# A change to a kernel

A Trainium2 kernel in Tile. Each change is traced through the code before it is run; then its result is given, and at the end why.

## The inputs

From the reference program:

~~~python
D_MODEL = 1024
BATCH = 1
SEQ = 1024
DEPTH = 2
GRID_W = 64
CTX_LEN = 256
N_MIXERS = 2
EPS = 1e-6
CHUNK = 128
A_WIDTH = 2 * D_MODEL
A_GROUPS = 8
A_GROUP_DIM = A_WIDTH // A_GROUPS
HEAD_DIM = 64
N_HEADS = D_MODEL // HEAD_DIM
N_KV_HEADS = 4
Q_PER_KV = N_HEADS // N_KV_HEADS
WINDOW = 128
BLOCK = 128
ROPE_THETA = 10000.0
N_FREQ = HEAD_DIM // 4
QKV_DIM = (N_HEADS + 2 * N_KV_HEADS) * HEAD_DIM
FFN_DIM = 2816
CONV_W = 3
N_LAYERS_A = (DEPTH + 1) // 2
N_LAYERS_B = DEPTH // 2
kernel_name = "hybrid_gmlp_swa_convglu_dit"
_drawn_inputs = setup_inputs
def setup_inputs(seed: int = 0) -> dict:
    key = jax.random.key(seed)
    ks = jax.random.split(key, 24)
    n = lambda k, shape: jax.random.normal(k, shape, jnp.float32)
    D, E, F = D_MODEL, A_WIDTH, FFN_DIM
    return {
        "x": n(ks[0], (BATCH, SEQ, D)),
        "c": n(ks[1], (BATCH, D)),
        "ctx": n(ks[2], (BATCH, CTX_LEN, D)),
        "c_ctx": n(ks[3], (D,)),
        "ada_w": n(ks[4], (DEPTH, D, 6 * D)) * (0.5 * D ** -0.5),
        "ada_b": n(ks[5], (DEPTH, 6 * D)) * 0.01,
        "norm_g": 1.0 + 0.05 * n(ks[6], (DEPTH, 4, D)),
        "a_w_in": n(ks[7], (N_LAYERS_A, D, 2 * E)) * D ** -0.5,
        "a_ln_g": 1.0 + 0.05 * n(ks[8], (N_LAYERS_A, E)),
        "a_ln_b": 0.02 * n(ks[9], (N_LAYERS_A, E)),
        "a_w_s": n(ks[10], (N_LAYERS_A, A_GROUPS, CHUNK, CHUNK)) * CHUNK ** -0.5,
        "a_b_s": 1.0 + 0.05 * n(ks[11], (N_LAYERS_A, A_GROUPS, CHUNK)),
        "a_w_out": n(ks[12], (N_LAYERS_A, E, D)) * E ** -0.5,
        "b_w_qkv": n(ks[13], (N_LAYERS_B, D, QKV_DIM)) * D ** -0.5,
        "b_b_qkv": 0.02 * n(ks[14], (N_LAYERS_B, QKV_DIM)),
        "b_sink": n(ks[15], (N_LAYERS_B, N_HEADS)),
        "b_w_o": n(ks[16], (N_LAYERS_B, N_HEADS * HEAD_DIM, D)) * (N_HEADS * HEAD_DIM) ** -0.5,
        "f_w_up": n(ks[17], (DEPTH, D, 2 * F)) * D ** -0.5,
        "f_conv_w": n(ks[18], (DEPTH, CONV_W, F)) * CONV_W ** -0.5,
        "f_conv_b": 0.02 * n(ks[19], (DEPTH, F)),
        "f_w_down": n(ks[20], (DEPTH, F, D)) * F ** -0.5,
    }
def setup_inputs(seed=0):
    import zlib
    import numpy as np
    out = dict(_drawn_inputs(seed))
    spreads = {}
    factors = {'a_ln_g': 5.141, 'a_ln_b': 8.0, 'a_b_s': 5.321, 'b_sink': 8.0, 'f_conv_b': 7.998}
    for name, (base, spread) in spreads.items():
        noise = np.random.default_rng([zlib.crc32(name.encode()), seed]).standard_normal(out[name].shape)
        drawn = base * np.exp(spread * noise) if base else spread * noise
        out[name] = __import__('jax').numpy.asarray(drawn.astype(out[name].dtype))
    for name, factor in factors.items():
        out[name] = (out[name] * factor).astype(out[name].dtype)
    return out
~~~

## The kernel

This version passes the check below. Parts that the changes do not touch are left out, as marked.

~~~python
from contextlib import ExitStack
import numpy as np
import concourse.bass as bass
import concourse.tile as tile
from concourse import mybir
from concourse.masks import make_identity
from concourse._compat import with_exitstack
F32 = mybir.dt.float32
F32R = mybir.dt.float32r
AF = mybir.ActivationFunctionType
ALU = mybir.AluOpType
P = 128
D = 1024
KD = D // P
SEQ = 1024
CTX = 256
E = 2048
FFN = 2816
NF = FFN // P
EPS = 1e-6
# ... lines 21 to 31 left out
):
# ... lines 33 to 45 left out
    V, S, G, T = Engine(nc.vector, "V"), Engine(nc.scalar, "S"), Engine(nc.gpsimd, "G"), Engine(nc.tensor, "T")
    Q = Engine(nc.sync, "Q")
    const = ctx.enter_context(tc.tile_pool(name="const", bufs=1))
    sb = ctx.enter_context(tc.tile_pool(name="sb", bufs=1))
    stage_pool = {}
    def open_pool(name, **leads):
        if stage_pool:
            stage_pool.pop("guard").__exit__(None, None, None)
        stage_pool["leads"] = leads
        stage_pool["guard"] = tc.tile_pool(name=name, bufs=1, reuse_waits="tile")
        stage_pool["pool"] = stage_pool["guard"].__enter__()
    open_pool("mix")
    ps = ctx.enter_context(tc.tile_pool(name="ps", bufs=1, space=bass.MemoryType.PSUM))
    dr = ctx.enter_context(tc.tile_pool(name="dr", bufs=1, space=bass.MemoryType.DRAM))
    uid = [0]
    def nm(s):
        uid[0] += 1
        return f"{s}_{uid[0]}"
    def t_raw():
        return sb.tile([P, 1024], F32, name=nm("raw"), tag="raw", bufs=3)
    leads = {"w": 16}
    def sb_lead(tag):
        n = leads.pop(tag, 0)
        if n:
            G.memset(sb.tile([P, n], F32, name=nm("lead"), tag="lead" + tag, bufs=1), 0.0)
    def t_row(dt=F32, shape=(P, 1024)):
        return sb.tile(list(shape), dt, name=nm("row"), tag="row", bufs=10)
    def t_edged(n):
        return sb.tile([P, 1088], F32, name=nm("row"), tag="row", bufs=10)[:, 0:n]
    def lead(tag):
        n = stage_pool["leads"].pop(tag, 0)
        if n:
            G.memset(stage_pool["pool"].tile([P, n], F32, name=nm("lead"), tag="lead" + tag, bufs=1), 0.0)
    def t_tmp(shape=(P, 640), dt=F32):
        return stage_pool["pool"].tile(list(shape), dt, name=nm("tmp"), tag="tmp", bufs=8)
    def t_big(shape, dt=F32R):
        lead("big")
        return stage_pool["pool"].tile(list(shape), dt, name=nm("big"), tag="big", bufs=8)
    def t_act(shape=(P, 2, 640), dt=F32R):
        lead("act")
        return stage_pool["pool"].tile(list(shape), dt, name=nm("act"), tag="act", bufs=6)
    def t_y(shape=(P, 5, 1024), dt=F32):
        lead("y")
        return stage_pool["pool"].tile(list(shape), dt, name=nm("y"), tag="y", bufs=1)
    def t_acc():
        return stage_pool["pool"].tile([P, 1024], F32, name=nm("acc"), tag="acc", bufs=2)
    def t_gate():
        return sb.tile([P, 1024], F32, name=nm("gate"), tag="gate", bufs=2)
    def t_sm(w=2):
        return sb.tile([P, w], F32, name=nm("sm"), tag="sm", bufs=24)
    def t_w(tag, dt=F32R, shape=(P, 1024)):
        sb_lead("w")
        return sb.tile(list(shape), dt, name=nm(tag), tag=tag, bufs=4)
    def psA(shape=(P, 2, 512)):
        return ps.tile(list(shape), F32, name=nm("psA"), tag="psA", bufs=2)
    def psB(shape=(P, 512)):
        return ps.tile(list(shape), F32, name=nm("psB"), tag="psB", bufs=4)
    def wsplit(dview, a):
        raw = t_raw()
        Q.dma_start(raw.rearrange("p (a b) -> p a b", a=a), dview)
        hi, lo = t_w("wh"), t_w("wl")
# ... lines 107 to 114 left out
        T.matmul(p, wh, xh, start=first, stop=False)
        T.matmul(p, wh, xl, start=False, stop=False)
        T.matmul(p, wl, xh, start=False, stop=last)
# ... lines 118 to 128 left out
        T.transpose(out=p[:, :R], in_=rows[:R, :], identity=ident[:R, :R])
# ... lines 130 to 139 left out
    mhalf = const.tile([P, 1], F32, name="mhalf")
# ... lines 141 to 153 left out
    def finish_cols(l, m, s, p, ks):
        dst = mod_cols(l, m, s)[:, ks]
        V.tensor_tensor(out=dst, in0=p, in1=abcols[:, 48 * l + 8 * m:48 * l + 8 * m + 8][:, ks], op=ALU.add)
# ... lines 157 to 160 left out
    def ada_sums(l, m, streams, accs, space=None):
        for k in range(KD):
            raw = (space or t_raw)()
            Q.dma_start(raw, ada_w[l, k * P:(k + 1) * P, m * D:(m + 1) * D])
            for s, acc in zip(streams, accs):
                cc = ccols[:, 8 * s + k:8 * s + k + 1]
                if k == 0:
                    ins = V.tensor_scalar(out=acc, in0=raw, scalar1=cc, scalar2=None, op0=ALU.mult)
                else:
                    ins = V.scalar_tensor_tensor(out=acc, in0=raw, scalar=cc, in1=acc, op0=ALU.mult, op1=ALU.add)
# ... lines 171 to 173 left out
    def ada_gate(l, m, streams, accs, own):
        bb, ng = t_row(), t_row()
        Q.dma_start(bb, ada_b[l, m * D:(m + 1) * D].partition_broadcast(P))
        Q.dma_start(ng, norm_g[l, 1 if m == 2 else 3].partition_broadcast(P))
        for s, acc in zip(streams, accs):
            g = acc if own else t_gate()
            hi, lo = (t_row(F32R), t_row(F32R)) if own else (t_w("wh"), t_w("wl"))
            S.copy(hi, acc)
            V.tensor_sub(lo, acc, hi)
            if own or l == 1:
                yield
            for h in range(2):
                hs = slice(h * 512, (h + 1) * 512)
                p = (psA if own else psB)((P, 512))
                T.matmul(p, ones_r, hi[:, hs], start=True, stop=False)
                T.matmul(p, ones_r, lo[:, hs], start=False, stop=True)
                V.tensor_tensor(out=g[:, hs], in0=p, in1=bb[:, hs], op=ALU.add)
            V.tensor_tensor(out=g, in0=g, in1=ng, op=ALU.mult)
            gates[(l, m, s)] = g
        yield
    def ada_cols(l, m, streams, accs, wide=False):
        for s, acc in zip(streams, accs):
            if (l, m) == (0, 0):
                p = psB()
                for k in range(KD):
                    T.matmul(p[:, k:k + 1], acc[:, k * P:(k + 1) * P], ones[:, 0:1], start=True, stop=True)
                finish_cols(l, m, s, p[:, 0:KD], slice(0, KD))
                continue
            tot = t_sm(KD)
            pw = psA((P, KD, P)) if wide else None
            for q in range(2):
                p = pw[:, 4 * q:4 * q + 4, :] if wide else psB((P, 4, P))
                for k in range(4):
                    kk = 4 * q + k
                    T.transpose(out=p[:, k, :], in_=acc[:, kk * P:(kk + 1) * P], identity=ident)
                V.tensor_reduce(out=tot[:, 4 * q:4 * q + 4], in_=p, op=ALU.add, axis=mybir.AxisListType.X)
            finish_cols(l, m, s, tot, slice(0, KD))
            if wide:
                yield
        yield
    def ada_steps(l, m, streams, own=False):
        accs = [(t_gate if own else t_acc)() for _ in streams]
        yield from ada_sums(l, m, streams, accs)
        yield from (ada_gate(l, m, streams, accs, own) if m in (2, 5) else ada_cols(l, m, streams, accs))
    gates = {}
    def chain(*gens):
        for g in gens:
            yield from g
    def step(gen, n=1):
        for _ in range(n):
            next(gen, None)
    xs = [None] + [dr.tile([10 * P, D], F32, name=f"xs{i}") for i in range(1, 4)]
    xT = [dr.tile([P, KD, 10 * P], F32, name=f"xT{i}") for i in range(4)]
    vscr = [dr.tile([5 * P, E], F32, name=f"vscr{i}") for i in range(2)]
    qscr = dr.tile([SEQ, 2 * D], F32, name="qscr")
    qraw = dr.tile([3, P, 512], F32, name="qraw")
# ... lines 230 to 235 stand in the diff
        return xs[stage][t * P:(t + 1) * P, :]
    nrst = [0]
    def rstd_of(src, spare=None):
        if spare is None:
            junk = t_tmp((P, 1024), mybir.dt.bfloat16)
        else:
            junk = spare.bitcast(mybir.dt.bfloat16)[:, 0:1024]
        r = rstT[:, nrst[0]:nrst[0] + 1]
        nrst[0] += 1
        ss = t_sm(1)
        S.activation(junk, src, AF.Square, accum_out=ss)
        G.tensor_scalar(out=ss, in0=ss, scalar1=1.0 / D, scalar2=EPS, op0=ALU.mult, op1=ALU.add)
        G.tensor_tensor(out=r, in0=ss, in1=mhalf, op=ALU.pow)
        return r
    def normed(src, dst, spare=None):
        r = rstd_of(src, spare)
        G.tensor_scalar(out=dst, in0=src, scalar1=r, scalar2=0.0, op0=ALU.mult, op1=ALU.add)
    def flip(stage, t, xn, wide=False, mod=None):
        xt = t_row(shape=(P, KD, P))
        pw = psA((P, KD, P)) if wide else None
        pq = [pw[:, 4 * q:4 * q + 4, :] if wide else psB((P, 4, P)) for q in range(2)]
        for k in range(KD):
            T.transpose(out=pq[k // 4][:, k % 4, :], in_=xn[:, k * P:(k + 1) * P], identity=ident)
        for k in range(KD if mod else 0):
            gg, sh = (mod_cols(mod[0], m, 0 if t < 8 else 1)[:, k:k + 1] for m in (mod[1] + 1, mod[1]))
            if k % 2:
                V.tensor_scalar(out=xt[:, k, :], in0=pq[k // 4][:, k % 4, :], scalar1=gg, scalar2=sh,
                                op0=ALU.mult, op1=ALU.add)
            else:
                S.activation(xt[:, k, :], pq[k // 4][:, k % 4, :], AF.Identity, bias=sh, scale=gg)
        for q in range(0 if mod else 2):
            S.copy(xt[:, 4 * q:4 * q + 4, :], pq[q])
        S.dma_start(xT[stage][:, :, t * P:(t + 1) * P], xt)
        return xt
    def hk(hb, z, k):
        if (z, k // 2) not in hb:
            hb[z, k // 2] = t_big((P, 2, 640))
        return hb[z, k // 2][:, k % 2, :]
    def build(hb, stage, l, mi, segs, zeros, W):
        tms = {}
        def load(k):
            tms[k] = t_tmp()
            for a, b in zeros:
                G.memset(tms[k][:, a:b], 0.0)
            for col, tok, n in segs:
                Q.dma_start(tms[k][:, col:col + n], xT[stage][:, k, tok:tok + n])
# ... lines 282 to 284 left out
        for k in range(KD):
            if k + 2 < KD:
                load(k + 2)
            tm = tms.pop(k)
            for col, tok, n in segs:
                s = 0 if tok < SEQ else 1
                V.tensor_scalar(out=tm[:, col:col + n], in0=tm[:, col:col + n],
                                scalar1=mod_cols(l, mi + 1, s)[:, k:k + 1], scalar2=mod_cols(l, mi, s)[:, k:k + 1],
                                op0=ALU.mult, op1=ALU.add)
            S.copy(hk(hb, 0, k)[:, 0:W], tm[:, 0:W])
            V.tensor_sub(hk(hb, 1, k)[:, 0:W], tm[:, 0:W], hk(hb, 0, k)[:, 0:W])
            yield
    def up_cols(p, w, hb, c0, hw, halves=(0, 1)):
        wh, wl = w
        for k in range(KD):
            for i, (a, z) in enumerate(((wh, 0), (wh, 1), (wl, 0))):
                b = hk(hb, z, k)
                for h in halves:
                    T.matmul(p[:, h, :hw], a[:, k, :], b[:, c0 + h * hw:c0 + (h + 1) * hw],
                             start=(k == 0 and i == 0), stop=(k == KD - 1 and i == 2))
    def wo_steps():
        for k in range(KD):
            raw = t_raw()
            Q.dma_start(raw, w_o[0, k * P:(k + 1) * P, :])
            hi, lo = t_row(F32R), t_row(F32R)
# ... lines 310 to 326 left out
    def gated(p, gate, y, part, junk):
        ss = t_sm(1)
        S.activation(junk, p, AF.Square, accum_out=ss)
        tc.keep_in_program_order(V.tensor_tensor(out=y, in0=p, in1=gate, op=ALU.mult))
        G.tensor_scalar(out=ss, in0=ss, scalar1=1.0 / D, scalar2=part, op0=ALU.mult, op1=ALU.add)
        return ss
    def late_norm(stage, t, banks, gate, mod, on_flip, rest=0):
        xr = t_row()
        Q.dma_start(xr, src_row(stage, t))
        y = t_row()
        ss = EPS
        for h in range(2):
            hs = slice(h * 512, (h + 1) * 512)
            ss = gated(banks[h], gate[:, hs], y[:, hs], ss, y.bitcast(mybir.dt.bfloat16)[:, 1024 * h:1024 * h + 512])
        yield 0
        r = t_sm(1)
        G.tensor_tensor(out=r, in0=ss, in1=mhalf, op=ALU.pow)
        V.scalar_tensor_tensor(out=xr, in0=y, scalar=r, in1=xr, op0=ALU.mult, op1=ALU.add)
# ... lines 345 to 347 left out
        for _ in range(1 + rest):
# ... lines 349 to 351 left out
    def post_norm(stage, t, y, gate, on_flip=None, spare=None, mod=None, own=False):
        xr = t_row()
# ... lines 354 to 361 left out
        V.tensor_tensor(out=xr, in0=xr, in1=y, op=ALU.add)
# ... lines 363 to 377 left out
    def down_group(w, f0, nf, acts, joff, y, first, order, last=None, build=iter(()), mids=(), own={}):
# ... lines 379 to 385 left out
        def mms(h, i, fs):
            if (h, i) not in part:
                part[(h, i)] = psB()
            j = joff[i]
            for f in fs:
                wh, wl = get(h, f // 2)
                ah, al = acts[f // 2]
                mm3(part[(h, i)], ah[:, f % 2, j:j + P], al[:, f % 2, j:j + P], wh[:, f % 2, :], wl[:, f % 2, :],
                    f == 0, f == nf - 1)
        def one(h, i, f0=0):
            mms(h, i, range(f0, nf))
            p = part.pop((h, i))
            hs = slice(h * 512, (h + 1) * 512)
# ... lines 399 to 415 left out
        seq = [(h, i) for h in range(2) for i in order]
        if own:
            seq = [(0, i) for i in order[:3]] + [(1, i) for i in order] + [(0, i) for i in order[3:]]
# ... lines 419 to 425 left out
    def finisher(stage, tiles, y, gate, order, on_flip=None, mod=None, own={}):
        def last(i, whole):
# ... lines 428 to 494 left out
    def w_hi(u, nb=0):
        hi, lo = t_w("wh"), t_w("wl")
# ... lines 497 to 499 left out
    def w_lo(u, nb=0):
        raw, hi, lo = raws.pop((nb, u))
# ... lines 502 to 516 left out
    def head_mm(k, part):
        wh, wl = w0[0, k // 2]
# ... lines 519 to 524 left out
        T.transpose(out=p, in_=rows[:R, :], identity=ident[:R, :R])
# ... lines 526 to 540 left out
        V.tensor_scalar(out=xn0[:, i, :], in0=xn0[:, i, :], scalar1=r, scalar2=None, op0=ALU.mult)
# ... lines 542 to 670 left out
    def gmlp(si, hb, tiles, gate, extra, between, pre_last, on_flip=None, head=None, order=(0, 1, 2, 3, 4), mod=None):
# ... lines 672 to 676 left out
        for nb in range(4):
# ... lines 678 to 680 left out
            for u in range(4 if nb or not head else 0):
                wh, wl = nxt
# ... lines 683 to 688 left out
                for k in range(2):
                    kk = 2 * u + k
                    for i in range(5):
                        hs = slice(i * P, (i + 1) * P)
# ... lines 693 to 705 left out
        G.tensor_scalar(out=rs, in0=mv[:, :, 1], scalar1=EPS, scalar2=None, op0=ALU.add)
        G.tensor_tensor(out=rs, in0=rs, in1=mhalf.to_broadcast([P, 5]), op=ALU.pow)
        V.scalar_tensor_tensor(out=nmr, in0=mv[:, :, 0], scalar=-1.0, in1=rs, op0=ALU.mult, op1=ALU.mult)
# ... lines 709 to 730 left out
        def s_part(f, wide=False):
# ... lines 732 to 758 left out
            ah, al = acts[f // 2]
# ... lines 760 to 762 left out
        def group(g, last=None, build=iter(()), mids=(), own={}):
            f0, n = groups[g]
            down_group(w_out[0], f0, n, [acts[m] for m in range(f0 // 2, (f0 + n) // 2)], joff, y, g == 0, order,
                       last, build, mids, own)
        ws = {0: nxt}
# ... lines 768 to 786 left out
    def split_into(dst, src):
        S.copy(dst[0], src)
        V.tensor_sub(dst[1], src, dst[0])
    def weights(l, f, out, plain):
# ... lines 791 to 794 left out
        def pair(*parts):
            hi, lo = t_w("wh"), t_w("wl")
# ... lines 797 to 813 left out
        G.tensor_tensor(out=t1, in0=b12, in1=b11, op=ALU.subtract)
        G.tensor_tensor(out=t3, in0=b22, in1=b12, op=ALU.subtract)
# ... lines 816 to 826 left out
    def lat_ffn(l, stage, n0, halos, gate, between, steady, ctx=None, after=None):
# ... lines 828 to 833 left out
        HL = {}
        home = 0
        for n in COMBOS:
            pitch = 512 + 2 * off[n]
            for c in range(2):
                HL[n, c] = []
                for z in range(2):
                    lead_ = (-home - 4 * off[n]) % 256 // 4
                    t = pool.tile([P, lead_ + 2 * pitch], F32R, name=nm("cmb"), tag="cmb%d_%d%s%d" % (l, z, n, c),
                                  bufs=1)
                    home += -(-4 * (lead_ + 2 * pitch) // 32) * 32
                    HL[n, c].append(t[:, lead_:].rearrange("p (k n) -> p k n", k=2))
        keep = pool.tile([P, NF], F32, name=nm("keep"), tag="keep", bufs=1)
        def t_s():
            return pool.tile([P, 512], F32, name=nm("s"), tag="s", bufs=2)
        A21 = [t_row(F32R, (P, 2, 2, 256)) for c in range(2)] if n0 else None
        def combine(g):
            for c in range(2):
                tt = [t_row(shape=(P, 2, 512)) for _ in range(2)]
                for q in range(2):
                    Q.dma_start(tt[q], xT[stage][:, 4 * q + 2 * c:4 * q + 2 * c + 2, g * 512:(g + 1) * 512])
                yield
                (a11, a21), (a12, a22) = [(t[:, :, 0:256], t[:, :, 256:512]) for t in tt]
                uw = [t_row(shape=(P, 2, 2, 256)) for _ in range(2)]
                s1, s2, s3, s4 = [t[:, i] for t in uw for i in range(2)]
                def put(n, src):
                    o = off[n] + g * 256
                    split_into([HL[n, c][z][:, :, o:o + 256] for z in range(2)], src)
                if ctx is not None:
                    lo, hi = (0, 4) if g == 0 else (0, 1)
                    for q in range(2):
                        for kk in range(2):
                            k = 4 * q + 2 * c + kk
                            v = tt[q][:, kk, lo * P:hi * P]
# ... lines 868 to 870 left out
                put("a11", a11)
                yield
                put("a12", a12)
                if n0 and g == 0:
                    split_into([A21[c][:, z] for z in range(2)], a21)
                yield
                put("a22", a22)
                V.tensor_tensor(out=s1, in0=a21, in1=a22, op=ALU.add)
                yield
                put("s1", s1)
                V.tensor_tensor(out=s2, in0=s1, in1=a11, op=ALU.subtract)
                yield
                put("s2", s2)
                V.tensor_tensor(out=s3, in0=a11, in1=a21, op=ALU.subtract)
                yield
                put("s3", s3)
                V.tensor_tensor(out=s4, in0=a12, in1=s2, op=ALU.subtract)
                yield
                put("s4", s4)
                yield
        def edge(xt):
            for q, n in enumerate(("a11", "a12")):
                for c in range(2):
                    both = xt[:, 4 * q + 2 * c:4 * q + 2 * c + 2, 0:1].to_broadcast([P, 2, 2])
                    V.tensor_copy(HL[n, c][0][:, :, 0:2], both)
                    V.tensor_sub(HL[n, c][1][:, :, 0:2], both, HL[n, c][0][:, :, 0:2])
        ahead = {}
        def conv_gate(f, a, N, b, where):
            c = t_row()[:, 0:N]
            S.activation(c, a[:, 1:1 + N], AF.Identity, bias=cb[:, f:f + 1], scale=cw[:, NF + f:NF + f + 1])
            V.scalar_tensor_tensor(out=c, in0=a[:, 0:N], scalar=cw[:, f:f + 1], in1=c, op0=ALU.mult, op1=ALU.add)
            V.scalar_tensor_tensor(out=c, in0=a[:, 2:2 + N], scalar=cw[:, 2 * NF + f:2 * NF + f + 1], in1=c,
                                   op0=ALU.mult, op1=ALU.add)
            def rest():
                S.activation(c, c, AF.Gelu_apprx_tanh)
                cv = c.rearrange("p (h n) -> p h n", n=256) if len(b.shape) == 3 else c
                V.tensor_tensor(out=cv, in0=cv, in1=b, op=ALU.mult)
                Q.dma_start(actd[f, :, where:where + N], c)
            late.append(rest)
# ... lines 910 to 915 stand in the diff
        def next_weights(nxt):
            W = ahead.pop("W")
            if nxt is None:
                return W, iter(())
            ahead["W"] = {}
            return W, weights(l, nxt[0], ahead["W"], nxt[1] in ("plain", "ctx"))
        def up_ctx(f, nxt, fill):
            W, more = next_weights(nxt)
            banks = [psB() for _ in range(2)]
            for bank, names in zip(banks, (("b11", "b21"), ("b12", "b22"))):
                for q in range(2):
                    for k in range(4):
                        wh, wl = (W[names[q]][z][:, k, :] for z in range(2))
                        mm3(bank[:, 0:CTX], wh, wl, cx[0, q][:, k, :], cx[1, q][:, k, :],
                            q == 0 and k == 0, q == 1 and k == 3)
                if bank is banks[0]:
                    a = t_edged(1028)
                    for e in (0, 1 + CTX):
                        G.memset(a[:, e:e + 1], 0.0)
                    S.copy(a[:, 1:1 + CTX], bank[:, 0:CTX])
                step(more)
                step(fill)
            step(more, 9)
            conv_gate(f, a, CTX, banks[1][:, 0:CTX], SEQ)
        def up_plain(f, nxt, fill):
            W, more = next_weights(nxt)
            X, X2, pY = psB(), psB(), psA()
            Y, Y2 = pY[:, 0, :], pY[:, 1, :]
            for pair_, half in ((("b11", "b21"), X), (("b12", "b22"), Y)):
                for q in range(2):
                    for k in range(4):
                        wh, wl = (W[pair_[q]][z][:, k, :] for z in range(2))
                        c, kk = k // 2, k % 2
                        first = HL["a11" if q == 0 else "a12", c]
                        second = [A21[c][:, z] for z in range(2)] if q == 0 else [t[:, :, 0:256] for t in HL["a22", c]]
                        lead = 2 if half is X else 0
                        for out, src, lo, n in ((half[:, 0:256 + lead], first, 2 - lead, 256 + lead),
                                                ((X2 if half is X else Y2)[:, 0:256], second, 0, 256)):
                            st, sp = q == 0 and k == 0, q == 1 and k == 3
                            xh, xl = (t[:, kk, lo:lo + n] for t in src)
                            T.matmul(out, wh, xh, start=st, stop=False, skip_group_check=True)
                            T.matmul(out, wh, xl, start=False, stop=False, skip_group_check=True)
                            T.matmul(out, wl, xh, start=False, stop=sp, skip_group_check=True)
                    step(fill)
                    step(more)
                if half is X:
                    a = t_edged(1028)
                    G.memset(a[:, 0:1], 0.0)
                    S.copy(a[:, 1:257], X[:, 2:258])
                    S.copy(a[:, 513:514], X[:, 1:2])
                    S.copy(a[:, 257:513], X2[:, 0:256])
                    G.tensor_copy(keep[:, f:f + 1], a[:, 512:513])
            step(more, 9)
            conv_gate(f, a, 512, pY[:, :, 0:256], 0)
        def up(f, groups, nxt):
            W, more = next_weights(nxt)
            ng = len(groups)
            n = 256 * ng
            c0 = 256 * groups[0]
            def product(bank, a, b, fresh):
                for k in range(4):
                    wh, wl = (W[b][z][:, k, :] for z in range(2))
                    lo = c0 + off[a]
                    xh, xl = (HL[a, k // 2][z][:, k % 2, lo:lo + n] for z in range(2))
                    out = bank[:, 0:n]
                    T.matmul(out, wh, xh, start=fresh and k == 0, stop=False, skip_group_check=True)
                    T.matmul(out, wh, xl, start=False, stop=False, skip_group_check=True)
                    T.matmul(out, wl, xh, start=False, stop=k == 3, skip_group_check=True)
            N = 512 * ng
            def halves(t):
                return t.rearrange("p (g h n) -> p g h n", h=2, n=256)
            def wide(t):
                return t.rearrange("p (g n) -> p g n", n=256)
            X, Y, Z = psB(), psB(), psB()
            step(more)
            product(X, "a11", "b11", True)
            s1 = t_s()[:, 0:n]
            S.copy(s1, X[:, 0:n])
            product(Y, "s2", "t2", True)
            b = t_row()[:, 0:N]
            b1, b2 = [halves(b)[:, :, h, :] for h in range(2)]
            S.copy(b1, wide(Y[:, 0:n]))
            V.tensor_tensor(out=b1, in0=b1, in1=wide(s1), op=ALU.add)
            run_late()
            product(Z, "s1", "t1", True)
            s5 = t_s()[:, 0:n]
            S.copy(s5, Z[:, 0:n])
# ... lines 1003 to 1008 stand in the diff
            av = halves(a[:, 1:1 + N])
            S.copy(av[:, :, 0, :], wide(X[:, 0:n]))
            if groups[0] == 0:
                G.memset(a[:, 0:1], 0.0)
            else:
# ... lines 1014 to 1019 stand in the diff
            step(more)
            product(Y, "a22", "t4", False)
            V.tensor_tensor(out=av[:, :, 1, :], in0=wide(Y[:, 0:n]), in1=wide(s1), op=ALU.add)
            step(more, 9)
            conv_gate(f, a, N, b, 512 * groups[0])
        halfs = [(f, "g1") for f in range(n0)]
        jobs = [(f, "ctx") for f in range(NF if ctx is not None else 0)] + [(f, "plain") for f in range(n0)]
        for n, f in enumerate(range(n0, NF)):
            jobs.append((f, "full"))
            if n % 3 == 2 and halfs:
                jobs.append(halfs.pop(0))
        ahead["W"] = {} if ctx is None else ctx["W"]
        first = weights(l, jobs[0][0], ahead["W"], True)
        if ctx is not None:
            fill = chain(between, combine(0), combine(1))
        else:
            for _ in combine(0):
                step(between)
            while not halos:
                step(between)
# ... lines 1040 to 1045 stand in the diff
                continue
# ... lines 1047 to 1055 stand in the diff
        ys, sums = {}, []
        KEEP = 5
        if ctx is not None:
            extra = chain(*[sums_of(pool, sums, 1, m, streams)
                            for m, streams in ((0, (0, 1)), (1, (0, 1)), (3, (0,)), (4, (0,)))])
        else:
            extra = iter(())
        def act_hl(k, own):
            raw = t_raw()
            Q.dma_start(raw, actd[k, :, 0:SEQ])
            hl = [t_w("w" + z) if own else pool.tile([P, 1024], F32R, name=nm("a" + z), tag="a" + z, bufs=7 if ctx is None else 6)
                  for z in "hl"]
            split_into(hl, raw)
            return hl
        def finish(t, h, p, part):
            hs = slice(h * 512, (h + 1) * 512)
            junk = pool.tile([P, 512], mybir.dt.bfloat16, name=nm("junk"), tag="junk", bufs=2)
            if h == 0:
                ys[t] = pool.tile([P, 1024], F32, name=nm("y"), tag="y%d" % t, bufs=1)
            return gated(p, gate(t)[:, hs], ys[t][:, hs], part, junk)
        parts, hls = {}, {}
        for h in range(2):
            pair = [psA() for _ in range(2)]
            banks = [pair[i // 2][:, i % 2, :] for i in range(4)] + [psB() for _ in range(4)]
            ws = {}
            def step_(n, i):
                (ah, al), (wh, wl) = hls[ks[n]], ws[n]
                tk = slice(i * P, (i + 1) * P)
                mm3(banks[i], ah[:, tk], al[:, tk], wh, wl, n == 0, n == NF - 1)
            def fetch(n):
                if h == 0 or n >= KEEP:
                    hls[ks[n]] = act_hl(ks[n], h == 0 and n < 2)
                if n % 2 == 0:
                    raw = t_raw()
                    for j in range(2):
                        Q.dma_start(raw[:, j * 512:(j + 1) * 512],
                                    w_down[l][ks[n + j] * P:(ks[n + j] + 1) * P, h * 512:(h + 1) * 512])
                    hi, lo = t_w("wh"), t_w("wl")
                    split_into((hi, lo), raw)
                    for j in range(2):
                        ws[n + j] = hi[:, j * 512:(j + 1) * 512], lo[:, j * 512:(j + 1) * 512]
            nk = NF - (2, 6 if ctx is None else 5)[h]
            if h == 1:
                ks.reverse()
            for n in range(nk):
                fetch(n)
                for i in range(8):
                    step_(n, i)
                if h or n < 14:
                    step(extra, 1 + (n % 4 == 1))
            for n in range(nk, NF):
                fetch(n)
            for i in range(8):
                for n in range(nk, NF):
                    step_(n, i)
                if h == 0:
                    parts[i] = finish(i, 0, banks[i], EPS)
                    continue
                ss = finish(i, 1, banks[i], parts[i])
                if ctx is not None:
                    active.append(lat_tail(stage, i, ys[i], ss))
                    tick()
                    continue
                xr = t_row()
                Q.dma_start(xr[:, 0:1024], src_row(stage, i))
                r = t_sm(1)
                G.tensor_tensor(out=r, in0=ss, in1=mhalf, op=ALU.pow)
                for q in range(2):
                    hs = slice(q * 512, (q + 1) * 512)
                    V.scalar_tensor_tensor(out=xr[:, hs], in0=ys[i][:, hs], scalar=r, in1=xr[:, hs],
                                           op0=ALU.mult, op1=ALU.add)
                    Q.dma_start(out[0, i * P:(i + 1) * P, hs], xr[:, hs])
# ... lines 1128 to 1133 stand in the diff
                            lambda: pool.tile([P, 1024], F32, name=nm("araw"), tag="araw", bufs=2))
        sums.append((m, streams, accs))
    def lat_tail(stage, t, y, ss):
        xr = t_row()
        Q.dma_start(xr, src_row(stage, t))
        r = t_sm(1)
        G.tensor_tensor(out=r, in0=ss, in1=mhalf, op=ALU.pow)
        V.scalar_tensor_tensor(out=xr, in0=y, scalar=r, in1=xr, op0=ALU.mult, op1=ALU.add)
        yield 0
        normed(xr, y, y)
        S.dma_start(xs[stage + 1][t * P:(t + 1) * P, :], xr)
        for _ in range(4):
            yield 0
        flip(stage + 1, t, y, True)
    def ctx_down(l, stage, gate, cols, after):
        banks = [[psB() for h in range(2)] for i in range(2)]
        ac, build_h = {}, None
        def load(k):
            if k >= NF:
                return
            n = min(4, NF - k)
            raw = t_raw()
            Q.dma_start(raw[:, 0:n * CTX].rearrange("p (k c) -> p k c", k=n),
                        actd[k:k + n, :, SEQ:].rearrange("k p c -> p k c"))
            hl = (t_w("wh"), t_w("wl")) if k == 0 else (t_row(F32R), t_row(F32R))
            S.copy(hl[0][:, 0:n * CTX], raw[:, 0:n * CTX])
            V.tensor_sub(hl[1][:, 0:n * CTX], raw[:, 0:n * CTX], hl[0][:, 0:n * CTX])
            ac.update({k + j: [t[:, j * CTX:(j + 1) * CTX] for t in hl] for j in range(n)})
        load(0)
        for k in range(NF):
            if k % 4 == 2:
                load(k + 2)
            raw = t_raw()
            Q.dma_start(raw, w_down[l][k * P:(k + 1) * P, :])
            hi, lo = t_w("wh"), t_w("wl")
            S.copy(hi, raw)
            V.tensor_sub(lo, raw, hi)
            for i in range(2):
                tk = slice(i * P, (i + 1) * P)
                for h in range(2):
                    hs = slice(h * 512, (h + 1) * 512)
                    mm3(banks[i][h], ac[k][0][:, tk], ac[k][1][:, tk], hi[:, hs], lo[:, hs], k == 0, k == NF - 1)
            tick()
            if k >= 2:
                step(cols)
            if build_h is not None:
                step(build_h, k % 2)
            elif not active:
                step(cols, 99)
                build_h = after()
        for i in range(2):
            active.append(late_norm(stage, 8 + i, banks[i], gate(8 + i), None, lambda t, xt: None, 2))
        if build_h is None:
            for _ in flushes(True):
                pass
            step(cols, 99)
            build_h = after()
        tick()
        for _ in build_h:
# ... lines 1193 to 1196 left out
    def flip0():
        xr = {}
# ... lines 1199 to 1214 left out
        for _ in range(9):
# ... lines 1216 to 1250 left out
        G.tensor_tensor(out=w1[:, 0], in0=sv[:, :, 1, :], in1=Sb, op=ALU.mult)
        G.tensor_tensor(out=w1[:, 1], in0=sv[:, :, 0, :], in1=Sb, op=ALU.mult)
        Cc = rp[:, t, o:o + 32].unsqueeze(1).unsqueeze(1).to_broadcast([P, nh, 2, 32])
        V.tensor_tensor(out=dv, in0=sv, in1=Cc, op=ALU.mult)
        V.tensor_tensor(out=dv[:, :, 0, :], in0=dv[:, :, 0, :], in1=w1[:, 0], op=ALU.subtract)
        V.tensor_tensor(out=dv[:, :, 1, :], in0=dv[:, :, 1, :], in1=w1[:, 1], op=ALU.add)
# ... lines 1257 to 1279 left out
        V.tensor_tensor(out=w, in0=w, in1=bqk[:, blk * 512:(blk + 1) * 512], op=ALU.add)
# ... lines 1281 to 1290 left out
        for _ in range(n):
# ... lines 1292 to 1297 left out
    def qkv(hb, tiles, extra, after, park):
        blks = (2, 0, 1)
        nxt = w_rows(w_qkv[0], 0, 2 * 512)
        for bi, blk in enumerate(blks):
# ... lines 1302 to 1304 left out
            for u in range(4):
                wh, wl = nxt
# ... lines 1307 to 1310 left out
                for k in range(2):
                    kk = 2 * u + k
                    for n, i in enumerate(idx):
                        hs = slice(i * P, (i + 1) * P)
# ... lines 1315 to 1395 left out
    G.affine_select(out=mask, in_=mask, compare_op=ALU.is_ge, fill=BIG, base=0,
                    pattern=[[1, 384]], channel_multiplier=-1)
    G.affine_select(out=mask, in_=mask, compare_op=ALU.is_ge, fill=BIG, base=256,
                    pattern=[[-1, 384]], channel_multiplier=1)
# ... lines 1400 to 1403 left out
    V.tensor_scalar(out=nsnk, in0=snk, scalar1=-1.0, scalar2=None, op0=ALU.mult)
    pairs = [(j, g, pr) for j in range(8) for g in range(4) for pr in range(2)]
    HEAD = 2
    def softmax(Pt, mx, es, dn, h0, NK):
        G.tensor_tensor(out=es, in0=snk[:, h0:h0 + 2], in1=mx[:, 0:2], op=ALU.add)
        for h in range(2):
            S.activation(Pt[h][:, 0:NK], Pt[h][:, 0:NK], AF.Exp, bias=mx[:, h:h + 1], scale=-1.0,
                         accum_out=dn[:, h:h + 1])
        S.activation(es, es, AF.Exp)
        G.tensor_tensor(out=dn, in0=dn, in1=es, op=ALU.add)
        G.tensor_tensor(out=dn, in0=dn, in1=mone, op=ALU.pow)
# ... lines 1415 to 1419 left out
    def att_a(j, g, pr):
# ... lines 1421 to 1427 left out
        if merged(j, g, pr):
            for h in range(2):
# ... lines 1430 to 1435 left out
                V.tensor_tensor_reduce(out=Pt[h][:, 0:NK], in0=sl.rearrange("p a b -> p (a b)")[:, 0:NK],
                                       in1=maskw[:, 0:NK], scale=1.0,
                                       scalar=nsnk[:, h0 + h:h0 + h + 1], op0=ALU.add, op1=ALU.min,
                                       accum_out=mx[:, h:h + 1])
# ... lines 1440 to 1450 left out
        for h in range(2):
            V.tensor_tensor_reduce(out=Pt[h][:, 0:NL], in0=sl[:, h, 0:NL], in1=mk_, scale=1.0,
                                   scalar=nsnk[:, h0 + h:h0 + h + 1], op0=ALU.add, op1=ALU.min,
                                   accum_out=mx[:, 2 + h:3 + h])
# ... lines 1455 to 1505 left out
    def o_steps(tiles):
        nt = len(tiles)
        ys = [t_acc() for n in range(nt)]
# ... lines 1509 to 1526 left out
        for h in range(2):
            pacc = psA()
            for k in range(KD):
                load(h * KD + k + 2)
                w, oc = wts.pop(h * KD + k), ocs.pop(h * KD + k)
                for i in range(nt):
                    hs = slice(i * P, (i + 1) * P)
# ... lines 1534 to 1550 left out
        for a, b, lo, n in sched:
# ... lines 1552 to 1587 left out
        tiles = sorted(last_rows)
# ... lines 1589 to 1610 left out
_OUTS = [((1, 1024, 1024), 'float32')]
# ... lines 1612 to 1621 left out
def kernel(**inputs):
# ... lines 1623 to 1631 left out
    for name in _INS + ["rope"]:
        a = data[name]
        arrays[f"in_{name}_dram"] = a
        args.append(nc.dram_tensor(f"in_{name}_dram", a.shape, _mybir.dt.from_np(a.dtype), kind="ExternalInput").ap())
    for i, (shape, dtype) in enumerate(_OUTS):
        dt = _mybir.dt.from_np(_np.dtype(dtype))
        args.append(nc.dram_tensor(f"out_{i}_dram", shape, dt, kind="ExternalOutput").ap())
# ... lines 1639 to 1641 left out
    got = tuple(r.results[0][f"out_{i}_dram"] for i in range(len(_OUTS)))
    return got[0]
~~~

## The check

Each version is built for the chip and then run in the instruction-level simulator with its race detector on. The run must end, and the outputs must be finite and agree with the reference within bounds. A version can fail by a data race, a semaphore race, a deadlock, NaN or inf, wrong values, a read of memory that it has not written, or a refusal by the build. The simulator fills memory that was never written with NaN and refuses most reads of bytes that still belong to an earlier tile. Tile gives a tile its slot at its first write; tiles of one tag take their slots in the order in which the code first writes them, while other ready work may be reordered; a deadlock over slots is found when the kernel is built.

## Change 1, to the kernel above

~~~diff
--- before.py
+++ after.py
@@ -230,6 +230,7 @@
     oscr = dr.tile([P, KD, 2, SEQ], F32, name="oscr")
     actd = dr.tile([NF, P, SEQ + CTX], F32, name="actd")
     woscr = dr.tile([2, KD, P, 2, 512], F32, name="woscr")
+    actc = dr.tile([4, NF // 2, P, 512], F32, name="actc")
     def src_row(stage, t):
         if stage == 0:
             return x_in[0, t * P:(t + 1) * P, :] if t < 8 else ctx_in[0, (t - 8) * P:(t - 7) * P, :]
@@ -910,6 +911,25 @@
             if len(b.shape) == 3 or N < 512:
                 run_late()
         late = []
+        fill_up = [iter(())]
+        def pair_sums(n, f0, f1):
+            r0, r1 = t_row(), t_row()
+            Q.dma_start(r0, actd[f0, :, 0:SEQ])
+            Q.dma_start(r1, actd[f1, :, 0:SEQ])
+            yield
+            a11, a21, a12, a22 = r0[:, 0:512], r0[:, 512:1024], r1[:, 0:512], r1[:, 512:1024]
+            u, w = t_row(), t_row()
+            s1, s2, s3, s4 = u[:, 0:512], u[:, 512:1024], w[:, 0:512], w[:, 512:1024]
+            V.tensor_tensor(out=s1, in0=a21, in1=a22, op=ALU.add)
+            yield
+            V.tensor_tensor(out=s2, in0=s1, in1=a11, op=ALU.subtract)
+            Q.dma_start(actc[0:2, n].rearrange("s p c -> p s c"), u.rearrange("p (s c) -> p s c", s=2))
+            yield
+            V.tensor_tensor(out=s3, in0=a11, in1=a21, op=ALU.subtract)
+            yield
+            V.tensor_tensor(out=s4, in0=a12, in1=s2, op=ALU.subtract)
+            Q.dma_start(actc[2:4, n].rearrange("s p c -> p s c"), w.rearrange("p (s c) -> p s c", s=2))
+            yield
         def run_late():
             while late:
                 late.pop(0)()
@@ -1003,6 +1023,7 @@
             V.tensor_tensor(out=s5, in0=s5, in1=s1, op=ALU.add)
             step(more)
             product(Y, "s3", "t3", False)
+            step(fill_up[0])
             S.copy(b2, wide(Y[:, 0:n]))
             product(X, "a12", "b21", False)
             a = t_edged(1028)
@@ -1014,6 +1035,7 @@
                 G.tensor_copy(a[:, 0:1], keep[:, f:f + 1])
             G.memset(a[:, 1 + N:2 + N], 0.0)
             step(more)
+            step(fill_up[0])
             product(Z, "s4", "b22", False)
             V.tensor_tensor(out=b2, in0=b2, in1=wide(s5), op=ALU.add)
             V.tensor_tensor(out=b1, in0=wide(Z[:, 0:n]), in1=b1, op=ALU.add)
@@ -1040,6 +1062,9 @@
             edge(halos[0])
             step(first, 9)
             fill = chain(between, combine(1))
+        made = [f for f, how in jobs if how in ("full", "g1")]
+        pairs = list(zip(made[0::2], made[1::2]))
+        sums_ = iter(())
         for (f, how), nxt in zip(jobs, jobs[1:] + [None]):
             if how != "full" and how != "g1":
                 (up_ctx if how == "ctx" else up_plain)(f, nxt, fill)
@@ -1047,9 +1072,19 @@
             if fill is not None:
                 step(fill, 100)
                 fill = None
+            if ctx is None:
+                fill_up[0] = sums_
             up(f, [1] if how == "g1" else [0, 1], nxt)
             step(steady)
+            n = made.index(f)
+            if ctx is None and n >= 2 and n % 2 == 0:
+                step(sums_, 9)
+                sums_ = pair_sums(n // 2 - 1, *pairs[n // 2 - 1])
         run_late()
+        if ctx is None:
+            step(sums_, 9)
+            down_blocks(l, stage, gate, pairs, pair_sums(len(pairs) - 1, *pairs[-1]))
+            return
         open_pool("down%d" % l)
         pool = stage_pool["pool"]
         ks = list(range(n0, NF)) + list(range(n0))
@@ -1128,6 +1163,169 @@
         if ctx is not None:
             step(extra, 99)
             ctx_down(l, stage, gate, chain(*[ada_cols(1, m, st, accs, True) for m, st, accs in sums]), after)
+    def down_blocks(l, stage, gate, pairs, rest):
+        open_pool("down%d" % l)
+        pool = stage_pool["pool"]
+        NP = len(pairs)
+        NG = (NP + 1) // 2
+        members = [list(range(2 * g, min(2 * g + 2, NP))) for g in range(NG)]
+        width = [512 * len(m) for m in members]
+        ys = [pool.tile([P, 1024], F32, name=nm("y"), tag="y%d" % t, bufs=1) for t in range(8)]
+        s1 = [pool.tile([P, 512], F32, name=nm("s1"), tag="s1%d" % i, bufs=1) for i in range(4)]
+        r1 = [pool.tile([P, 1024], F32, name=nm("r1"), tag="r1%d" % g, bufs=1) for g in range(NG)]
+        r12 = [pool.tile([P, 1024], F32, name=nm("r12"), tag="r12%d" % g, bufs=1) for g in range(NG)]
+        r22 = [t_row() for _ in range(NG)]
+        def w_part(dst, g, second, h):
+            for j, m in enumerate(members[g]):
+                f = pairs[m][second]
+                Q.dma_start(dst[:, j * 512:(j + 1) * 512], w_down[l][f * P:(f + 1) * P, h * 512:(h + 1) * 512])
+        sides = {"p1": (0, 0), "p2": (1, 0), "p4": (1, 512)}
+        kinds = {"p5": 0, "p6": 1, "p7": 2, "p3": 3}
+        ready = {}
+        def fetch(p, g):
+            n = width[g]
+            raw = t_raw()
+            if p in kinds:
+                a = members[g][0]
+                Q.dma_start(raw[:, 0:n].rearrange("p (k c) -> p k c", c=512),
+                            actc[kinds[p], a:a + len(members[g])].rearrange("k p c -> p k c"))
+            else:
+                second, o = sides[p]
+                for j, m in enumerate(members[g]):
+                    Q.dma_start(raw[:, j * 512:(j + 1) * 512], actd[pairs[m][second], :, o:o + 512])
+            if p == "p1":
+                w_part(r1[g], g, 0, 0)
+                w_part(r12[g], g, 0, 1)
+                w_part(r22[g], g, 1, 1)
+                src = r1[g]
+            elif p == "p6":
+                V.tensor_sub(r1[g][:, 0:n], r12[g][:, 0:n], r1[g][:, 0:n])
+                src = t_row()
+                V.tensor_sub(src[:, 0:n], r22[g][:, 0:n], r1[g][:, 0:n])
+            elif p == "p7":
+                src = t_row()
+                V.tensor_sub(src[:, 0:n], r22[g][:, 0:n], r12[g][:, 0:n])
+            elif p == "p5":
+                src = r1[g]
+            elif p == "p3":
+                src = r22[g]
+            else:
+                src = t_raw()
+                w_part(src, g, 1, 0)
+                if p == "p4":
+                    V.tensor_sub(src[:, 0:n], src[:, 0:n], r22[g][:, 0:n])
+                    V.tensor_tensor(out=src[:, 0:n], in0=src[:, 0:n], in1=r1[g][:, 0:n], op=ALU.add)
+            ops = []
+            for x, tiles in ((raw, [pool.tile([P, 1024], F32R, name=nm("a" + z), tag="a" + z, bufs=3) for z in "hl"]),
+                             (src, [t_w("w" + z) for z in "hl"])):
+                split_into([t[:, 0:n] for t in tiles], x[:, 0:n])
+                ops.append(tiles)
+            ready[p, g] = ops
+        def mms(bank, p, g, js, i, first, last):
+            (ah, al), (wh, wl) = ready[p, g]
+            for j in js:
+                ws = slice(j * 512, (j + 1) * 512)
+                tk = slice(j * 512 + i * P, j * 512 + (i + 1) * P)
+                T.matmul(bank, ah[:, tk], wh[:, ws], start=first, stop=False, skip_group_check=True)
+                T.matmul(bank, ah[:, tk], wl[:, ws], start=False, stop=False, skip_group_check=True)
+                T.matmul(bank, al[:, tk], wh[:, ws], start=False, stop=last and j == js[-1], skip_group_check=True)
+                first = False
+        pa = [psA() for _ in range(2)]
+        A = [pa[i // 2][:, i % 2, :] for i in range(4)]
+        B = {}
+        def after(p):
+            for i in range(4):
+                hi, lo = ys[i], ys[i + 4]
+                if p == "p1":
+                    S.copy(s1[i], A[i])
+                elif p == "p6":
+                    V.tensor_tensor(out=hi[:, 512:1024], in0=B[0][i], in1=s1[i], op=ALU.add)
+                elif p == "p7":
+                    V.tensor_tensor(out=lo[:, 512:1024], in0=B[0][i], in1=s1[i], op=ALU.add)
+                elif p == "p4":
+                    V.tensor_tensor(out=lo[:, 0:512], in0=B[0][i], in1=s1[i], op=ALU.add)
+                elif p == "p5":
+                    V.tensor_tensor(out=lo[:, 512:1024], in0=B[1][i], in1=lo[:, 512:1024], op=ALU.add)
+                elif p == "p3":
+                    V.tensor_tensor(out=hi[:, 512:1024], in0=B[1][i], in1=hi[:, 512:1024], op=ALU.add)
+        def junk(n):
+            return pool.tile([P, 1024], mybir.dt.bfloat16, name=nm("junk"), tag="junk", bufs=2)[:, 0:n]
+        def store(t, xr, q):
+            hs = slice(q * 512, (q + 1) * 512)
+            Q.dma_start(out[0, t * P:(t + 1) * P, hs], xr[:, hs])
+        def whole(t):
+            xr = t_row()
+            Q.dma_start(xr[:, 0:1024], src_row(stage, t))
+            ss, r = t_sm(1), t_sm(1)
+            S.activation(junk(1024), ys[t], AF.Square, accum_out=ss)
+            G.tensor_scalar(out=ss, in0=ss, scalar1=1.0 / D, scalar2=EPS, op0=ALU.mult, op1=ALU.add)
+            G.tensor_tensor(out=r, in0=ss, in1=mhalf, op=ALU.pow)
+            V.scalar_tensor_tensor(out=ys[t], in0=ys[t], scalar=r, in1=gate(t), op0=ALU.mult, op1=ALU.mult)
+            V.tensor_tensor(out=xr, in0=xr, in1=ys[t], op=ALU.add)
+            for q in range(2):
+                store(t, xr, q)
+        parts = {}
+        def half(t):
+            ss = t_sm(1)
+            v = ys[t][:, 512:1024]
+            S.activation(junk(512), v, AF.Square, accum_out=ss)
+            G.tensor_scalar(out=ss, in0=ss, scalar1=1.0 / D, scalar2=EPS, op0=ALU.mult, op1=ALU.add)
+            V.tensor_tensor(out=v, in0=v, in1=gate(t)[:, 512:1024], op=ALU.mult)
+            parts[t] = ss
+        def final(t, bank):
+            xr = t_row()
+            Q.dma_start(xr[:, 0:1024], src_row(stage, t))
+            ss = gated(bank, gate(t)[:, 0:512], ys[t][:, 0:512], parts[t], junk(512))
+            r = t_sm(1)
+            G.tensor_tensor(out=r, in0=ss, in1=mhalf, op=ALU.pow)
+            for q in range(2):
+                hs = slice(q * 512, (q + 1) * 512)
+                V.scalar_tensor_tensor(out=xr[:, hs], in0=ys[t][:, hs], scalar=r, in1=xr[:, hs],
+                                       op0=ALU.mult, op1=ALU.add)
+                store(t, xr, q)
+        seq = []
+        fillers = {"p6": 0, "p7": 1, "p4": 2}
+        for p in ("p1", "p6", "p7", "p4", "p5", "p3"):
+            seq += [(p, g) for g in range(NG)]
+            if p in fillers:
+                seq.append(("p2", fillers[p]))
+        tail = [("p2", g) for g in range(3, NG)]
+        todo = seq + tail
+        chores = []
+        got = 0
+        for n, (p, g) in enumerate(seq):
+            while got < min(n + 3, len(todo)):
+                fetch(*todo[got])
+                got += 1
+            if p == "p6" and g == 0:
+                B[0] = [psB() for _ in range(4)]
+            if p == "p5" and g == 0:
+                B[1] = [psB() for _ in range(4)]
+            banks = A if p in ("p1", "p2") else B[0] if p in ("p6", "p7", "p4") else B[1]
+            js = list(range(len(members[g])))
+            fresh = g == 0 and p in ("p1", "p6", "p5")
+            for j in js:
+                for i in range(4):
+                    mms(banks[i], p, g, [j], i, fresh and j == 0, g == NG - 1 and j == js[-1])
+            if g == NG - 1:
+                after(p)
+                if p == "p5":
+                    chores += [lambda t=t: whole(t) for t in range(4, 8)]
+                if p == "p3":
+                    chores += [lambda t=t: half(t) for t in range(4)]
+            elif chores:
+                chores.pop(0)()
+            if p == "p1":
+                step(rest, 2)
+        while got < len(todo):
+            fetch(*todo[got])
+            got += 1
+        for i in range(4):
+            while chores:
+                chores.pop(0)()
+            for p, g in tail:
+                mms(A[i], p, g, list(range(len(members[g]))), i, False, g == NG - 1)
+            final(i, A[i])
     def sums_of(pool, sums, l, m, streams):
         accs = [pool.tile([P, 1024], F32, name=nm("dacc"), tag="dacc%d%d" % (m, s), bufs=1) for s in streams]
         yield from ada_sums(l, m, streams, accs,
~~~

### Trace

1. The hunks, in order.
   - DRAM tile `actc` [4, 11, 128, 512].
   - `fill_up` and the generator `pair_sums`: four `row` tiles, reads of `actd`, writes of `actc`.
   - Two `step(fill_up[0])` calls inside `up`.
   - `made`, `pairs`, `sums_`.
   - The loop starts one `pair_sums` per two finished channels; with `ctx is None` it calls `down_blocks` and returns.
   - `down_blocks`: a new "down" pool (`y`, `s1`, `r1`, `r12`, `ah/al`, `junk`), six `row` tiles `r22`, tags `raw`, `wh/wl`, `sm`, two `psA` tiles and two sets of four `psB`.

2. Counts. `made` holds the "full" and "g1" jobs. Every channel in 0..21 is either full, or plain plus g1, so the length is 22, provided all `halfs` pop; the earlier kernel needed that too, for its tokens 512 and up. Then NP = 11, NG = 6, the first five groups have width 1024 and the last 512. `actc` dim 1 is NF // 2 = 11, so n = 10 is in range.

3. Is `actd[f1]` written before `pair_sums` reads it? With n = 2, pair 0 is `made[0], made[1]`. The store of `made[1]` sits in `late` and is issued by `run_late()` inside `up(made[2])`. `pair_sums(0)` is created after that `up` and first stepped in `up(made[3])`. For a g1 channel, tokens 0..511 came from the plain job, which flushes at once through `len(b.shape) == 3`. At n = 20 pair 9 is created; `run_late()` and `step(sums_, 9)` precede `down_blocks`, and pair 10 goes in as `rest`. Reads follow writes in traced order, so Tile orders them.

4. Are `actc` bytes read before written? `rest` has five yields and gets two steps after each p1 group, so it is done by n = 2. The first `actc` fetch is p6 group 0, sequence index 6, made at n = 4. Group 5, which reads pair 10, is index 11, fetched at n = 9. `u` holds s1, s2 into rows 0:2 and `w` holds s3, s4 into 2:4; `kinds` maps p5, p6, p7, p3 to 0, 1, 2, 3. Consistent.

5. Algebra. Tokens split at 512, channels by first and second of a pair, columns at 512.
   - p6's fetch makes `r1` = b12 - b11 = t1 and `src` = b22 - t1 = t2.
   - p7 uses b22 - b12 = t3.
   - p4 uses b21 - b22 + t1 = -t4.
   - p5 uses `r1` after p6 changed it, so t1. p3 uses b22.
   
   The left sides are a11, a12, a22, s1 = a21+a22, s2 = s1-a11, s3 = a11-a21, s4 = a12-s2. That is the Winograd set.

6. Do results land in the right tiles? `hi, lo = ys[i], ys[i + 4]`, so `hi` is the upper token tile. After p6, `hi` right half = p1+p6. After p7, `lo` right half adds p7. After p4, `lo` left half = p1+p6+p7-a22·t4 = c21. After p5, `B[1]` adds to `lo` right half: c22. After p3, `B[1]` = p5+p3 plus p1+p6 = c12 in `hi`. Bank `A` gets p1 then all of p2 = c11. `whole` runs on 4..7, `half` and `final` on 0..3. Matches.

7. PSUM. `psA` is two tiles of two banks, `psB` four banks: eight in all. Each accumulator owns a full 2 KiB bank, so one group's start cannot clear another's bits. Starts occur at p1, p6, p5 with g = 0, j = 0 only; inside `mms` `first = False` after one matmul. Is continuing after a stop safe? The Trainium skill's PSUM page says `last_mm` acts like 0x0 and allows a synchronised read in mid-group. The `start=False` matmuls therefore add, as intended. `B[1]`'s first write follows `after("p4")`, the last read of `B[0]`; its slots are freed by earlier code.

8. Row slots, bufs=10. In `up`, one crowded point is the second visit: `r0, r1, u, w`, plus `a, b` and the next weights' `t24`, with the previous `b, c` ended by `run_late` before the new `a`. About seven are live there. In the down stage: `r22[0..2]`, then `r0, r1, u`, `r22[3]`, `w`: eight. `rest` ends at n = 2, then `r22[4], r22[5]`, then one `src` at a time: six plus a few. `xr` of `whole` comes with p3, when `r22` is draining. No tile needs a slot whose release is traced after it. What `steady` holds for this layer is left out.

9. Other rings. `fetch` runs to n + 3, so operands n, n+1, n+2 are live; `ah/al` have 3 buffers, `wh/wl` 4. `fetch(n+2)` is traced after `mms` of n - 1. At the end indices 39, 40, 41 are live together: exactly 3, and 41 is fetched after step 38's matmuls. `raw` has 3; one fetch uses at most two, both dead after the split. `sm` has 24; four `parts` are held.

10. Space. Down pool in bytes: `ys` 32768, `s1` 8192, `r1` 24576, `r12` 24576, `ah/al` 24576, `junk` 4096; sum 118784. The combos pool holds seven names × 2 × 2 tiles of at least 4096 = 114688, plus `s` 4096 and `keep` 96: at least 118880. That pool fits beside the same `sb`, and `open_pool` closes it before the next opens. The new pool is smaller, so it fits. Tag clash: `r1%d` gives r10..r15 and `r12%d` gives r120..r125; distinct.

11. Unwritten bytes. The last group writes and reads only 0:512, through `n` and `js = [0]`. `ys` halves are each written before `whole`, `half` or `final` read them; `gated` writes the left half of 0..3. `halves` added at p3's last group are drained by `while chores` before `final(0)` uses `parts`.

12. Operand legality. Each vector op takes at most one PSUM input (`B[..]`, with `s1` or `ys` from SBUF). GpSimd ops touch only `ss`, `r`, `mhalf`. Matmul operands are F32R tiles written by copies and subtractions; the output is 512 fp32 wide. Norm: squares are taken before the gate multiplies in `whole`, `half` and `gated`, and EPS is added once per tile.

13. Closures. `fill_up[0]` is `iter(())` in the layer with `ctx`, so `step` is harmless. `down_blocks` is defined before any call runs.

14. Weighing: no fault found. The riskiest access is the reuse of `r1` in place across p1, p6, p4 and p5, closed by `V.tensor_sub(r1[g][:, 0:n], r12[g][:, 0:n], r1[g][:, 0:n])` coming after p1's split and before every t1 reader. The left-out `steady` leaves some doubt on row slots. A pass is forecast.

Verdict before the run: it passes the check (chance of passing: 85 in 100).

### Result

The version passed the check.

## Why change 1 passed

A near version produced NaN or inf:

~~~text
NonfiniteError: actc_106 has 65536 nan elements, 100%
~~~

From that version to this one:

~~~diff
--- before.py
+++ after.py
@@ -1084,5 +1084,5 @@
         if ctx is None:
             step(sums_, 9)
-            down_blocks(l, stage, gate, pairs)
+            down_blocks(l, stage, gate, pairs, pair_sums(len(pairs) - 1, *pairs[-1]))
             return
         open_pool("down%d" % l)
@@ -1164,5 +1164,5 @@
             step(extra, 99)
             ctx_down(l, stage, gate, chain(*[ada_cols(1, m, st, accs, True) for m, st, accs in sums]), after)
-    def down_blocks(l, stage, gate, pairs):
+    def down_blocks(l, stage, gate, pairs, rest):
         open_pool("down%d" % l)
         pool = stage_pool["pool"]
@@ -1316,4 +1316,6 @@
             elif chores:
                 chores.pop(0)()
+            if p == "p1":
+                step(rest, 2)
         while got < len(todo):
             fetch(*todo[got])
~~~

The easiest place to break is the eleventh pair. `made` has 22 channels and `pairs` has 11. The loop makes `pair_sums(n // 2 - 1, ...)` only for even `n` from 2 to 20, so it produces pairs 0 to 9. Pair 10 comes only from `pair_sums(len(pairs) - 1, *pairs[-1])`, passed as `rest` and driven by `step(rest, 2)` inside `if p == "p1"`. Its second store, `actc[2:4, n]`, precedes its fifth `yield`, reached at the p1 group with n = 2. Group 5, `members[5] = [10]`, is first read from `actc` by p6, sequence index 11, which is fetched at n = 9. The stores are therefore traced before the reads, and Tile orders them.

The near version lacks exactly those lines. It calls `down_blocks(l, stage, gate, pairs)`, so `actc[:, 10]` is never written and holds the simulator's NaN fill. The message gives 65536 elements, 100% NaN; one kind of one pair is 128 × 512 = 65536. The message does not name the read; likely it is p6's fetch of `actc[1, 10:11]`. The deciding rule comes from the check's statement and the message: the simulator fills memory that was never written with NaN, and reading such a float DRAM tile is reported as NaN.

On a chip. No chip run of this version is shown, and a pass in the simulator leaves that open.

The trace in hindsight. The forecast was right. Step 4 decided it: `rest` ends before index 11 is fetched. Step 8 has one false order: it puts `r22[4]` after the end of `rest`. At n = 2 the fetch of index 4 comes before the steps, so `r22[4]` is first written while `r1` and `u` are still to be read for s4, and `w` for its store. With `r22[0..3]` that is again eight, because the last read of `r0`, for s3, is traced at n = 1; counting `r0` as not yet released gives nine, and the tag has ten. Step 2 on the `halfs`, step 8 on `steady` and step 10 on `COMBOS` and its pool rest partly on left-out lines. The pass settles those for the build and simulator only.

To carry over. When a loop produces scratch data one item late, count the items made against the items read, and for the last item find the line that makes it and show it is traced before the first reader.
